# A change to a kernel

A Trainium2 kernel in raw Bass. Each change is traced through the code before it is run; then its result is given, and at the end why.

## The inputs

From the reference program:

~~~python
D_MODEL = 1024
BATCH = 1
SEQ = 256
DEPTH = 2
DEC_BATCH = 8
DEC_SEQ = 4
PAST_LEN = 256
PAGE_SIZE = 128
N_HEADS = 8
HEAD_DIM = D_MODEL // N_HEADS
IDX_HEADS = 8
IDX_DIM = 64
IDX_TOPK = 256
IDX_QBLOCK = 64
ATTN_SCALE = HEAD_DIM ** -0.5
ATTN_SPLITS = (N_HEADS * HEAD_DIM,
               2 * N_HEADS * HEAD_DIM,
               3 * N_HEADS * HEAD_DIM,
               3 * N_HEADS * HEAD_DIM + IDX_HEADS * IDX_DIM,
               3 * N_HEADS * HEAD_DIM + IDX_HEADS * IDX_DIM + IDX_DIM)
ATTN_IN = 3 * N_HEADS * HEAD_DIM + IDX_HEADS * IDX_DIM + IDX_DIM + IDX_HEADS
GM_CHUNK = 128
GM_WIDTH = D_MODEL
GM_GROUPS = 8
GM_GROUP_DIM = GM_WIDTH // GM_GROUPS
D_FF = 2816
N_EXPERTS = 8
TOP_K_EXPERTS = 2
D_FF_EXPERT = 3584
N_ATTN_LAYERS = (DEPTH + 1) // 2
N_GMLP_LAYERS = DEPTH // 2
EPS = 1e-6
NEG = -1e30
kernel_name = 'dsa_gmlp_hybrid_step'
~~~

The reference program's inputs, by name, type and shape:

~~~text
x_prompt: float32 [1, 256, 1024]
x_sample: float32 [8, 4, 1024]
cache_k: float32 [1, 20, 128, 8, 128]
cache_v: float32 [1, 20, 128, 8, 128]
cache_kidx: float32 [1, 20, 128, 64]
page_table: int32 [8, 2]
norm_mix: float32 [2, 1024]
norm_ffn: float32 [2, 1024]
attn_w_in: float32 [1, 1024, 3656]
attn_g_q: float32 [1, 128]
attn_g_k: float32 [1, 128]
attn_g_kidx: float32 [1, 64]
attn_w_out: float32 [1, 1024, 1024]
gm_w_in: float32 [1, 1024, 2048]
gm_ln_g: float32 [1, 1024]
gm_ln_b: float32 [1, 1024]
gm_w_s: float32 [1, 8, 128, 128]
gm_b_s: float32 [1, 8, 128]
gm_w_out: float32 [1, 1024, 1024]
ffn_w_gate: float32 [1, 1024, 2816]
ffn_w_up: float32 [1, 1024, 2816]
ffn_w_down: float32 [1, 2816, 1024]
moe_w_router: float32 [1, 1024, 8]
moe_w_gate: float32 [1, 8, 1024, 3584]
moe_w_up: float32 [1, 8, 1024, 3584]
moe_w_down: float32 [1, 8, 3584, 1024]
~~~

## The kernel

This version passes the check below. Parts that the changes do not touch are left out, as marked.

~~~python
import itertools
from contextlib import ExitStack
import concourse.bass as bass
from concourse import mybir
from concourse.alu_op_type import AluOpType as ALU
F32 = mybir.dt.float32
F32R = mybir.dt.float32r
I32 = mybir.dt.int32
ACT = mybir.ActivationFunctionType
AX = mybir.AxisListType
P = 128
D = 1024
KD = D // P
NP = 256
NSEQ, TS = 8, 4
NS = NSEQ * TS
T = NP + NS
ROWS = [P, P, NS]
H, HD = 8, 128
IH, ID = 8, 64
PAST = 256
PAGES = PAST // P
# ... lines 23 to 27 left out
CH = 512
# ... lines 29 to 31 left out
EPS = 1e-6
NEG = -1e30
MARK = -3e38
MARKED = -2e38
SCALE = HD ** -0.5
# ... lines 37 to 42 stand in the diff
WD = 3
GATE, UP, DOWN = range(3)
HALF = SLOT // 2
BODY = []
# ... lines 47 to 55 left out
class Bank:
# ... lines 57 to 59 left out
    def add(self, name, consumer):
        self.index[name] = len(self.order)
        self.order.append(consumer)
    def ap(self, name):
        return self.banks[self.index[name] % len(self.banks)]
    def full(self, name):
        return self.full_sem, self.index[name] + 1
    def freed(self, name):
        n = self.index[name]
        who = self.order[n]
        return self.freed_sem[who], self.order[:n + 1].count(who)
    def free_sem(self, name):
        return self.freed_sem[self.order[self.index[name]]]
    def room(self, engine, name):
        n = self.index[name] - len(self.banks)
        if n >= 0:
            who = self.order[n]
            engine.wait_ge(self.freed_sem[who], self.order[:n + 1].count(who))
def build(nc, a, out):
    ctx = ExitStack()
    def sem(name):
        return ctx.enter_context(nc.semaphore(name))
    def sb(name, shape, dt=F32, stack=None):
        return (stack or ctx).enter_context(nc.sbuf_tensor(name, shape, dt))
    def both(name, shape, stack=None):
# ... lines 85 to 98 left out
    ident = sb("ident", [P, P])
    ones = sb("ones", [P, P])
    upper = sb("upper", [P, P])
    iota = sb("iota", [P, P])
    epst = sb("epst", [P, 1])
    trunk = ExitStack()
    xT = sb("xT", [P, KD, T], stack=trunk)
    hT, hT_r = both("hT", [P, KD, T], trunk)
    bmask = sb("bmask", [NS, NSEQ], stack=trunk)
    rep4 = sb("rep4", [TS, NS], stack=trunk)
    gT = sb("gT", [P, 35], stack=trunk)
# ... lines 110 to 112 left out
    hE, hE_r = both("hE", [P, KD, T], early)
# ... lines 114 to 119 left out
    rep8 = sb("rep8", [IH, P], stack=early)
    small = sb("small", [35, P], stack=early)
    assert TS * NSEQ + TS + 4 + 2 * P >= SEL0 + H * NS
    selm = sb("selm", [P, 2, NS], stack=early)
    rep32 = sb("rep32", [NS, P], stack=early)
    wi = sb("wi", [P, 2, IH], stack=early)
    wiT = sb("wiT", [IH, NS], stack=early)
    selw = sb("selw", [P, 2, NS], stack=early)
# ... lines 128 to 140 left out
    xin = ktok
    hN = big[:, 0:KD * T].rearrange("p (k t) -> p k t", k=KD)
# ... lines 143 to 163 left out
    pt_i = sb("pt_i", [1, NSEQ * PAGES], I32, stack=early)
    under = ExitStack()
    tok = sb("tok", [P, 3, D], stack=under)
    qz = sb("qz", [P, H * NSEQ, NS], stack=under)
# ... lines 168 to 173 left out
    hL, hL_r = both("hL", [P, KD, T], dense)
# ... lines 175 to 244 left out
    banks = [ctx.enter_context(nc.psum_tensor(f"bank{i}", [P, 512], F32)) for i in range(8)]
    a_full, a_act, a_dve = sem("a_full"), sem("a_act"), sem("a_dve")
    b_full, b_act, b_dve = sem("b_full"), sem("b_act"), sem("b_dve")
    A = Bank(banks[0:6], a_full, {"act": a_act, "dve": a_dve})
# ... lines 249 to 260 stand in the diff
    kt_free, part_used = sem("kt_free"), sem("part_used")
    v_head, v_tail, v_used, o_used = (sem(n) for n in ("v_head", "v_tail", "v_used", "o_used"))
    pair_ok, stat_zero, stat_head = (sem(n) for n in ("pair_ok", "stat_zero", "stat_head"))
    qz_ok = sem("qz_ok")
    stored, kv_stored = sem("stored"), sem("kv_stored")
    ln_ok, lnroot, ws_ok, wsS_ok = (sem(n) for n in ("ln_ok", "lnroot", "ws_ok", "wsS_ok"))
    mk_ok, mix_ok, ln_bad = (sem(n) for n in ("mk_ok", "mix_ok", "ln_bad"))
    moe_zero, neg_m1, ex_ok, sel_ok, items_ok = (sem(n) for n in ("moe_zero", "neg_m1", "ex_ok", "sel_ok", "items_ok"))
    d_head, d_tail, p_tail, d_used = (sem(n) for n in ("d_head", "d_tail", "p_tail", "d_used"))
    h_head, h_tail, hh_head, hh_tail = (sem(n) for n in ("h_head", "h_tail", "hh_head", "hh_tail"))
    q_head, q_tail, q_used = sem("q_head"), sem("q_tail"), sem("q_used")
    usq_ok, usum_ok, r_ok, rk_ok, silu_ok, prod_ok, gelu_ok = (sem(n) for n in
        ("usq_ok", "usum_ok", "r_ok", "rk_ok", "silu_ok", "prod_ok", "gelu_ok"))
    late_ok = sem("late_ok")
    ss_zero, ss_ok, ssum_ok, rroot, uT_ok, wrg_ok = (sem(n) for n in
        ("ss_zero", "ss_ok", "ssum_ok", "rroot", "uT_ok", "wrg_ok"))
    t_full, pg_full, ga_full, sc_full = (sem(n) for n in ("t_full", "pg_full", "ga_full", "sc_full"))
    ro_full, xgr_ok = sem("ro_full"), sem("xgr_ok")
    wcol_zero, wcol_ok, ix_full, to_ok, from_ok, w_ok, y_out = (sem(n) for n in
        ("wcol_zero", "wcol_ok", "ix_full", "to_ok", "from_ok", "w_ok", "y_out"))
    x_set, z_set, xg_in, z_in, xtok_in = (sem(n) for n in ("x_set", "z_set", "xg_in", "z_in", "xtok_in"))
    gathers, scatters = sem("gathers"), sem("scatters")
    heTh_ok, xgh_ok, hoh_ok, yh_ok = (sem(n) for n in ("heTh_ok", "xgh_ok", "hoh_ok", "yh_ok"))
    sg_ok, he_ok, heT_ok, xg_ok, pickT_ok, y_ok, pick_ok, sc_ok = (sem(n) for n in
        ("sg_ok", "he_ok", "heT_ok", "xg_ok", "pickT_ok", "y_ok", "pick_ok", "sc_ok"))
    SCORES = {3 + g: g for g in range(6)}
# ... lines 287 to 294 stand in the diff
        A.add(("qi", p), "act" if p % 2 == 0 else "dve")
    A.add("ki", "dve")
    A.add("wi", "dve")
# ... lines 298 to 309 stand in the diff
        elif n == 2:
            A.add("isel", "dve")
        elif n in SCORES:
# ... lines 313 to 415 left out
    def w3(name, n=CH, k=KD, ring=ring):
        return ring[slot[name]][:, 0:k * n].rearrange("p (k f) -> p k f", k=k)
# ... lines 418 to 440 left out
        return w3(tile, width, ring=ring)[:, :, P * q:P * q + P]
# ... lines 442 to 448 left out
    def value_heads(n):
        return vh[:, (n + 2) % NV, :]
    def of_pair(g, pg, e, part, bank=None):
# ... lines 452 to 485 left out
    x_prompt, x_sample = a["x_prompt"][0], a["x_sample"].rearrange("b t d -> (b t) d")
# ... lines 487 to 497 left out
    N_STORED = 0
    def rows_of(pair, m):
        return pair[0][P * m:P * m + P, :] if m < 2 else pair[1]
# ... lines 501 to 515 stand in the diff
                    pg = sp.value_load(pt_i[0:1, j:j + 1], min_val=0, max_val=n_pool - 1)
                    sp.dma_start(kip[:, j, 0, :], a["cache_kidx"][0][bass.ds(pg, 1), :, :].rearrange("o s d -> (o s) d"))\
                      .then_inc(kip_in, 16)
            if n == RING - 1:
                sp.wait_ge(*A.full(("is", 5)))
                sp.wait_ge(*A.freed("wrep"))
                sp.wait_ge(*A.freed("isel"))
            if name == ("vp", 3):
                for group, pair, rows in (("v", o_v, tok), ("kt", o_k, ktok)):
                    for half in range(2):
                        sp.wait_ge(*A.freed((group, 2, half)))
                    for m in range(3):
                        sp.dma_start(rows_of(pair, m), rows[0:ROWS[m], m, :]).then_inc(kv_stored, 16)
            s, got = n % RING, w_in[n % RING]
            if name == "qi":
                sp.dma_start(tile_cols(s, CH), cols(w_att, QI0, CH)).then_inc(got, 16)
            elif name == "kiwi":
                t = tile_cols(s, SMALLW)
                sp.dma_start(t[:, :, 0:ID], cols(w_att, KI0, ID)).then_inc(got, 16)
                sp.dma_start(t[:, :, ID:2 * ID], cols(w_att, KI0, ID)).then_inc(got, 16)
                sp.dma_start(t[:, :, 2 * ID:SMALLW], cols(w_att, WI0, IH)).then_inc(got, 16)
            elif name[0] in ("q", "k", "v"):
                c0 = {"q": Q0, "k": K0, "v": V0}[name[0]] + CH * name[1]
                sp.dma_start(tile_cols(s, CH), cols(w_att, c0, CH)).then_inc(got, 16)
            elif name[0] in ("kp", "vp"):
                for j in range(2 * PAGES):
                    pg = sp.value_load(pt_i[0:1, 4 * name[1] + j:4 * name[1] + j + 1], min_val=0, max_val=n_pool - 1)
                    src = cache[name[0]][bass.ds(pg, 1), :, :].rearrange("o s c -> (o s) c")
                    sp.dma_start(ring[s][:, D * j:D * j + D], src).then_inc(got, 16)
            elif name[0] == "wo":
                sp.dma_start(tile_cols(s, CH), cols(w_o, CH * name[1], CH)).then_inc(got, 16)
            elif name[0] in ("fg", "fu"):
                w = w_fg if name[0] == "fg" else w_fu
                width = min(CH, DFF - CH * name[1])
                sp.dma_start(tile_cols(s, width), cols(w, CH * name[1], width)).then_inc(got, 16)
# ... lines 551 to 556 left out
            elif name[0] in ("gv", "gu"):
                c0 = (D if name[0] == "gv" else 0) + CH * name[1]
                sp.dma_start(tile_cols(s, CH), cols(w_gi, c0, CH)).then_inc(got, 16)
            elif name[0] == "go":
                sp.dma_start(tile_cols(s, CH), cols(w_go, CH * name[1], CH)).then_inc(got, 16)
        def expert_tile(e, g, kind, c):
            s, got = expert_slot(g), w_in[expert_slot(g)]
            if kind != DOWN:
                w = a["moe_w_gate" if kind == GATE else "moe_w_up"][0]
                src = w[bass.ds(e, 1), :, CH * c:CH * c + CH].rearrange("o (k p) f -> p (o k) f", p=P)
                sp.dma_start(tile_cols(s, CH), src).then_inc(got, 16)
# ... lines 568 to 572 left out
        for g, (kind, c) in enumerate(PRO + BODY):
            if g < RING:
                sp.wait_ge(*stream[N0 + g - RING][1])
            else:
                sp.wait_ge(q_tail, U0 + 2 * (g - RING + 1))
            expert_tile(c // NCH, g, kind, c % NCH)
        sp.wait_ge(items_ok, 1)
        last_item = sp.value_load(cnt_i[0:1, 0:1], min_val=E - 1, max_val=ITEMS - 1)
        def expert_body(i, tiles):
            for t, (kind, c) in enumerate(tiles):
                g = len(PRO) + t
                sp.wait_ge(q_tail, i * HI + (U0 + 2 * (g - RING + 1)))
                expert_tile((i + c // NCH) % E, g, kind, c % NCH)
        with sp.Fori(1, last_item) as i:
# ... lines 587 to 589 left out
    def _(pool):
# ... lines 591 to 595 left out
        def memsets(*pairs):
            for t, v in pairs:
                last = nc.gpsimd.memset(t, v)
            link(last)
# ... lines 600 to 606 stand in the diff
        last.then_inc(zeros, 1)
        memsets((rep8[:], 0.0), (selm4[:], 0.0), (rep32[:], 0.0), (rep4[:], 0.0), (bmask[:], 1.0),
                (vmask3[:], 1.0), (upper[:], 1.0))
        select(rep8[:].rearrange("k (j h t) -> k j h t", j=4, h=IH), ALU.not_equal, 1.0, 0,
# ... lines 611 to 621 left out
        nc.gpsimd.iota(iota[:], [[1, P]], base=0, channel_multiplier=0,
                       allow_small_or_imprecise_dtypes=True).then_inc(const, 1)
        pool.wait_ge(kip_in, 16 * NSEQ * PAGES)
        nc.gpsimd.tensor_copy(kip[:, :, 1, :], kip[:, :, 0, :]).then_inc(kip2_ok, 1)
        def tail_of(n):
            pool.wait_ge(d_head, n + 1)
            nc.gpsimd.tensor_tensor(in_tile(n, ring_r), in_tile(n), its_heads(n).bitcast(F32), ALU.subtract)\
# ... lines 629 to 641 stand in the diff
        pool.wait_ge(smask_ok, 2)
        select(sc0[:], ALU.is_ge, NEG, 0, [[-1, P]], 1)
        select(sc1[:], ALU.is_ge, NEG, P, [[-1, NP]], 1).then_inc(masked, 1)
        pool.wait_ge(*A.freed("wrep"))
# ... lines 646 to 711 left out
    def _(act):
# ... lines 713 to 718 left out
        def copy(dst, src):
            return nc.scalar.activation(dst, src, ACT.Copy)
        def store(dst, src):
            nonlocal N_STORED
            N_STORED += 1
            act.dma_start(dst, src).then_inc(stored, 16)
        split = [0]
        def heads_before(stop):
            while split[0] < stop:
# ... lines 728 to 732 left out
                copy(its_heads(n), in_tile(n)).then_inc(d_head, 1)
                split[0] += 1
        def h_heads(ready, seen, src=hL):
            for c in range(KD):
# ... lines 737 to 761 stand in the diff
            act.wait_ge(*A.full(("qi", p)))
            bank = A.ap(("qi", p))
            for j in range(2):
                h, r = 2 * p + j, slice(ID * j, ID * j + ID)
                copy(qiz[r, h, :], bank[r, 0:T])
                last = copy(qix[r, :, h, :], bank[r, NP:T].rearrange("p (b t) -> p b t", t=TS))
            last.then_inc(a_act, 1)
        take_qi(0)
        act.wait_ge(*B.full(("ssq", 0)))
        nc.scalar.activation(rt[:], B.ap(("ssq", 0))[:, 0:T], ACT.Sqrt, bias=epst[:, 0:1], scale=1.0 / D)\
# ... lines 772 to 774 left out
        h_heads(h_ready, 0, hN)
# ... lines 776 to 779 left out
        nc.scalar.activation(rt[:], B.ap("kissq")[:, 0:T], ACT.Sqrt, scale=1.0 / P).then_inc(b_act, 1)
        heads_before(3)
        for q in range(4):
            act.wait_ge(*A.full(("kipt", q)))
            copy(kipT[:, 4 * q:4 * q + 4, :], A.ap(("kipt", q))[:].rearrange("p (a s) -> p a s", a=4)).then_inc(a_act, 1)
        def take_indexer(n):
            if n == 0:
# ... lines 787 to 789 left out
                copy(kitok[0:NS, 2, :], kio[0:NS, 2, 0:ID]).then_inc(a_act, 1)
                for g in range(2):
                    act.wait_ge(*A.full(("iss", g)))
                    nc.scalar.activation(rls[:, g, :], A.ap(("iss", g))[:, 0:WS], ACT.Relu, scale=ID ** -0.5)\
                      .then_inc(a_act, 1)
            elif n in SCORES:
                g = SCORES[n]
                act.wait_ge(h_tail, KD)
                act.wait_ge(*A.full(("is", g)))
                nc.scalar.activation(rl[:, g, :], A.ap(("is", g))[:], ACT.Relu, scale=ID ** -0.5).then_inc(a_act, 1)
        for n in range(17):
# ... lines 801 to 806 left out
            if n >= 1:
# ... lines 808 to 811 left out
                nc.scalar.activation(rt2[:, j % 2, :], B.ap(("qkn", j))[:, 0:T], ACT.Sqrt, bias=epst[:, 0:1],
                                     scale=1.0 / HD).then_inc(b_act, 1)
# ... lines 814 to 820 left out
        for m in range(3):
            act.wait_ge(*A.full(("v", m, 0)))
            copy(tok[0:ROWS[m], m, 0:CH], A.ap(("v", m, 0))[0:ROWS[m], :]).then_inc(a_act, 1)
        for m in range(3):
            act.wait_ge(*A.full(("kt", m, 0)))
            copy(ktok[0:ROWS[m], m, 0:CH], A.ap(("kt", m, 0))[0:ROWS[m], :]).then_inc(a_act, 1)
# ... lines 827 to 833 left out
        def take_kt(n):
# ... lines 835 to 837 left out
            copy(KT[:, n % 2, 0:4, :], A.ap(("ktr", n, 0))[:].rearrange("p (h s) -> p h s", h=4)).then_inc(a_act, 1)
        def value_head(n):
            act.wait_ge(*arrived_at["vp", n // 4])
            if n >= NV:
                act.wait_ge(v_used, n - NV + 1)
            copy(value_heads(n), value_page(n)).then_inc(v_head, 1)
        def take_pair(i):
# ... lines 845 to 847 left out
            copy(so_sb[:, i % 2, 0:CH], A.ap(("ov", i, 0))[:]).then_inc(a_act, 1)
        take_kt(0)
        value_head(0)
        for b in range(NSEQ):
# ... lines 852 to 854 left out
            if 1 <= b <= NU:
# ... lines 856 to 859 left out
                copy(PT[:, u % 2, :], A.ap(("pt", u))[:]).then_inc(a_act, 1)
            if 2 * b + 2 < NPG:
                take_kt(2 * b + 2)
            if 2 <= b <= NU + 1:
                u = b - 2
                act.wait_ge(*A.full(("o", u)))
                hs, i = unit_heads[u], unit_tile[u]
                nh = len(hs)
                copy(hT[:, hs[0]:hs[0] + nh, P * i:P * i + P],
# ... lines 869 to 877 stand in the diff
            bank = A.ap(("spt", g))
            act.wait_ge(*A.full(("spt", g)))
            copy(own[:, P * g:P * g + P], bank[0:NS, 2 * P:3 * P])
            for pg in range(PAGES):
                for e in range(2):
                    last = copy(of_pair(g, pg, e, 0), of_pair(g, pg, e, 0, bank))
            last.then_inc(stat_head, 1)
        for n in range(3, NPG):
            value_head(n)
# ... lines 887 to 890 left out
        copy(so_rows, B.ap("so")[:, 0:2 * P]).then_inc(b_act, 1)
        act.wait_ge(*B.full("sot"))
        copy(hT[:, :, NP:T], B.ap("sot")[:, 0:H * NS].rearrange("p (h q) -> p h q", h=H)).then_inc(b_act, 1)
        def hidden_head(f):
            act.wait_ge(prod_ok, f + 1)
            copy(hh[:, f, :], hhl[:, f, :]).then_inc(hh_head, 1)
# ... lines 897 to 929 left out
        nc.scalar.activation(rk[0:NS, 2:3], sums[0:NS, T + 2 * E:T + 2 * E + 1], ACT.Sqrt, bias=epst[0:NS, 0:1],
                             scale=1.0 / D)
        nc.scalar.activation(rt[:], sums[:, 0:T], ACT.Sqrt, bias=epst[:, 0:1], scale=1.0 / D).then_inc(b_act, 1)
        for half in range(2):
            heads_before(GV0 + QU * half + QU + WD)
            for m in range(3):
# ... lines 936 to 938 left out
                nc.scalar.activation(gv[0:r, m, CH * half:CH * half + CH], A.ap(("gv", m, half))[0:r, :], ACT.Gelu,
                                     scale=rk[0:r, m:m + 1]).then_inc(a_act, 1)
        for q in range(2):
            act.wait_ge(*A.full(("wst", q)))
            copy(wsT[:, 4 * q:4 * q + 4, :], A.ap(("wst", q))[:].rearrange("p (g i) -> p g i", g=4)).then_inc(a_act, 1)
# ... lines 944 to 981 left out
        for m in range(3):
            for half in range(2):
                act.wait_ge(*A.full(("ho", m, half)))
                r = ROWS[m]
                nc.scalar.activation(token_rows(m, 0)[:, CH * half:CH * half + CH], A.ap(("ho", m, half))[0:r, :], ACT.Copy,
                                     scale=rtok[0:r, m:m + 1]).then_inc(hoh_ok, 1)
# ... lines 988 to 1024 left out
        def act_body(i, tiles):
            halves = 2 * len(tiles)
            last = tiles is LAST
            for p in range(3, halves if last else halves + 3):
# ... lines 1029 to 1037 left out
                if p == TURN_PICK + 2 and last:
                    act.wait_ge(pg_full, 1)
                    copy(pickT[:, 0:T], banks[7][:, 0:T]).then_inc(pickT_ok, 1)
# ... lines 1041 to 1049 left out
            for half in range(2):
                part = slice(CH * half, CH * half + CH)
                if last:
                    copy(ysbh[:, part], banks[4 + half][:]).then_inc(yh_ok, 1)
# ... lines 1054 to 1064 left out
    def _(dve):
# ... lines 1066 to 1072 left out
        def tails_before(stop):
            while split[0] < stop:
                n = split[0]
                dve.wait_ge(d_head, n + 1)
                v.tensor_tensor(in_tile(n, ring_r), in_tile(n), its_heads(n).bitcast(F32), ALU.subtract)\
                 .then_inc(d_tail, 1)
                split[0] += 1
        def h_tail_of(c):
            turned[0] += 1
            dve.wait_ge(h_head, turned[0])
            v.tensor_tensor(hL_r[:, c, :], hL[:, c, :], hT_r[:, c, :].bitcast(F32), ALU.subtract).then_inc(h_tail, 1)
# ... lines 1084 to 1090 stand in the diff
            if m == 0:
                v.tensor_copy(rt[:], usq[:, 0, :]).then_inc(usum_ok, 1)
            else:
# ... lines 1094 to 1107 stand in the diff
        link(v.tensor_scalar(madd_t[:], vmask[:], 1.0, -NEG, ALU.subtract, ALU.mult))
        dve.wait_ge(sq_act, 1)
        link(v.tensor_tensor(hT[:, 0:4, :], hT[:, 0:4, :], hT[:, 4:8, :], ALU.add))
        link(v.tensor_tensor(hT[:, 0:2, :], hT[:, 0:2, :], hT[:, 2:4, :], ALU.add))
        v.tensor_tensor(hT[:, 0, :], hT[:, 0, :], hT[:, 1, :], ALU.add).then_inc(sq_dve, 1)
        dve.wait_ge(zeros, 1)
        def take_qi(p):
            dve.wait_ge(*A.full(("qi", p)))
            bank = A.ap(("qi", p))
# ... lines 1117 to 1120 left out
            last.then_inc(a_dve, 1)
        take_qi(1)
        dve.wait_ge(*B.freed(("ssq", 0)))
        v.scalar_tensor_tensor(out=kieps[:], in0=rt[:], scalar=EPS * P, in1=rt[:], op0=ALU.mult, op1=ALU.mult)\
         .then_inc(kieps_ok, 1)
        dve.wait_ge(kieps_ok, 1)
        link(v.reciprocal(rt[:], rt[:]))
# ... lines 1128 to 1133 stand in the diff
                               op0=ALU.mult, op1=ALU.mult).then_inc(a_dve, 1)
        dve.wait_ge(*A.full("wi"))
# ... lines 1136 to 1144 stand in the diff
        def take_sample_scores():
            dve.wait_ge(*A.full("isel"))
            v.tensor_copy(scs[:], A.ap("isel")[0:NS, 0:WS]).then_inc(a_dve, 1)
            dve.wait_ge(*A.freed("isel"))
            link(v.tensor_tensor(scs[:, PAST:WS], scs[:, PAST:WS], vmask[:], ALU.mult))
            link(v.tensor_tensor(scs[:, PAST:WS], scs[:, PAST:WS], madd_t[:], ALU.add))
        def scores():
            for i, scx in ((0, sc0), (1, sc1)):
                w = P * (i + 1)
                per = CH // w
                for h in range(IH):
# ... lines 1156 to 1159 left out
                    if h == 0:
                        ins = v.tensor_scalar(scx[:], src, wi[:, i, h:h + 1], None, ALU.mult)
# ... lines 1162 to 1171 left out
        def rounds():
# ... lines 1173 to 1185 left out
            v.tensor_scalar(sc0[:], sc0[:], MARKED, NEG, ALU.is_gt, ALU.mult).then_inc(smask_ok, 1)
            v.tensor_scalar(sc1[:], sc1[:], MARKED, NEG, ALU.is_gt, ALU.mult).then_inc(smask_ok, 1)
            link(v.tensor_scalar(scs[:], scs[:], MARKED, NEG, ALU.is_gt, ALU.mult))
            link(v.tensor_tensor(scs[:, PAST:WS], scs[:, PAST:WS], madd_t[:], ALU.min))
            v.tensor_copy(madd_s[:, 0:PAST], scs[:, 0:PAST])
            link(v.tensor_scalar(scs[:, PAST:WS], scs[:, PAST:WS], NEG, None, ALU.subtract))
            own = madd_s[:, PAST:PAST + NS].rearrange("p (b t) -> p b t", t=TS)
            link(v.tensor_tensor(own, scs[:, PAST:WS].unsqueeze(1).broadcast_to([NS, NSEQ, TS]),
                                 bmask[:].unsqueeze(2).broadcast_to([NS, NSEQ, TS]), ALU.mult))
            v.tensor_scalar(madd_s[:, PAST:PAST + NS], madd_s[:, PAST:PAST + NS], NEG, None, ALU.add).then_inc(mk_ok, 1)
            yield
        choosing = itertools.chain(scores(), rounds())
        for n in range(16):
            dve.wait_ge(*B.freed(("qkn", n)))
            link(v.reciprocal(rt2[:, n % 2, :], rt2[:, n % 2, :]))
            dst, g = (qT, 32) if n < 8 else (kT, 33)
            v.scalar_tensor_tensor(out=dst[:, n % 8, :], in0=A.ap(("qk", n))[:, 0:T], scalar=gT[:, g:g + 1],
                                   in1=rt2[:, n % 2, :], op0=ALU.mult, op1=ALU.mult).then_inc(a_dve, 1)
            if n == 2:
                take_sample_scores()
            for _ in range(0 if n < 4 else 1 if n < 9 else 2):
                next(choosing, None)
        for _ in choosing:
            pass
        for name, dst in (("v", tok), ("kt", ktok)):
            for m in range(3):
                r = ROWS[m]
                dve.wait_ge(*A.full((name, m, 1)))
                v.tensor_copy(dst[0:r, m, CH:D], A.ap((name, m, 1))[0:r, :]).then_inc(a_dve, 1)
        def softmax_in(u, rows, nh, w, bank, mask, freed=a_dve):
            half = sm[0:rows, u % 2, 0:nh * w].rearrange("p (h w) -> p h w", h=nh)
            if u >= 2:
                dve.wait_ge(*A.full(("pt", u - 2) if u - 2 < NU else ("spt", u - 2 - NU)))
# ... lines 1219 to 1226 left out
        def softmax_out(u, rows, nh, w, half):
            dve.wait_ge(exp_ok, u + 1)
            link(v.reciprocal(st[0:rows, 2 * (u % 2) + 1, 4:4 + nh], st[0:rows, 2 * (u % 2) + 1, 0:nh]))
            v.tensor_tensor(half, half, st[0:rows, 2 * (u % 2) + 1, 4:4 + nh].unsqueeze(2).broadcast_to([rows, nh, w]),
                            ALU.mult).then_inc(p_ok, 1)
        def take_kt(n):
# ... lines 1233 to 1235 left out
            v.tensor_copy(KT[:, n % 2, 4:8, :], A.ap(("ktr", n, 1))[:].rearrange("p (h s) -> p h s", h=4))\
             .then_inc(a_dve, 1)
        def value_tail(n):
            dve.wait_ge(v_head, n + 1)
            v.tensor_tensor(value_page(n, ring_r), value_page(n), value_heads(n).bitcast(F32), ALU.subtract)\
             .then_inc(v_tail, 1)
        def take_pair(i):
# ... lines 1243 to 1245 left out
            v.tensor_copy(so_sb[:, i % 2, CH:D], A.ap(("ov", i, 1))[:]).then_inc(a_dve, 1)
# ... lines 1247 to 1249 left out
        for b in range(NSEQ):
            if b == NSEQ - 1:
                dve.wait_ge(*A.full("mrep"))
                v.tensor_copy(maddr[:], A.ap("mrep")[:, 0:PAST + NS]).then_inc(a_dve, 1)
# ... lines 1254 to 1263 left out
        dve.wait_ge(*A.freed("mrep"))
        halves = []
        for g in range(2):
            dve.wait_ge(*B.full(("ss", g)))
# ... lines 1268 to 1276 stand in the diff
            for pg in range(PAGES):
                for e in range(2):
                    last = v.tensor_tensor(of_pair(g, pg, e, 1), of_pair(g, pg, e, 0, A.ap(("spt", g))),
                                           of_pair(g, pg, e, 0).bitcast(F32), ALU.subtract)
            last.then_inc(a_dve, 1)
        for n in range(3, NPG):
            value_tail(n)
# ... lines 1284 to 1286 left out
        def residual(name, m):
            dve.wait_ge(*A.full((name, m)))
            v.tensor_tensor(xT[:, m, :], xT[:, m, :], A.ap((name, m))[:, 0:T], ALU.add).then_inc(a_dve, 1)
# ... lines 1290 to 1304 left out
        for f in range(NFB):
# ... lines 1306 to 1308 left out
            v.tensor_tensor(sg[:, f % 2, :], A.ap(("fg", f))[:, 0:T], rt[:], ALU.mult).then_inc(a_dve, 1)
# ... lines 1310 to 1313 left out
            v.tensor_tensor(hhl[:, f, :], A.ap(("fu", f))[:, 0:T], rt[:], ALU.mult).then_inc(a_dve, 1)
            dve.wait_ge(*A.freed(("fu", f)))
            dve.wait_ge(silu_ok, f + 1)
            v.tensor_tensor(hhl[:, f, :], hhl[:, f, :], sg[:, f % 2, :], ALU.mult).then_inc(prod_ok, 1)
# ... lines 1318 to 1335 left out
        v.tensor_tensor(wrg[:], wr[:], gT[:, 24:32].unsqueeze(2).broadcast_to([P, KD, E]), ALU.mult).then_inc(wrg_ok, 1)
# ... lines 1337 to 1543 left out
    def _(pe):
        mm = nc.tensor.matmul
        tr = nc.tensor.transpose
# ... lines 1547 to 1559 left out
        def project(group, tile, col, ready, rhs=hT, k=KD, width=P, ncols=T):
            A.room(pe, group)
            for c in range(k):
                if ready is not None:
                    pe.wait_ge(ready[0], ready[1] + c)
                last = mm(A.ap(group)[0:width, 0:ncols], tile[:, c, col:col + width], rhs[:, c, 0:ncols],
                          start=(c == 0), stop=(c == k - 1))
            last.then_inc(a_full, 1)
        def spare(bank, left, right, times):
            for _ in range(times):
                mm(bank[:], left, right, start=True, stop=True)
# ... lines 1571 to 1576 left out
        def project_split(group, n, tails, ready=None, heads=hT_r):
# ... lines 1578 to 1580 left out
            for c in range(KD):
                if ready is not None:
                    pe.wait_ge(h_tail, ready + c)
# ... lines 1584 to 1586 left out
            last.then_inc(a_full, 1)
        def to_tokens(group, src, m, half, ready):
# ... lines 1589 to 1593 left out
            last.then_inc(a_full, 1)
        def project_tokens_split(name, half, n0, tails, seen=None):
            for m in range(3):
                A.room(pe, (name, m, half))
            for q in range(QU):
                pe.wait_ge(*its_tails_ready(n0 + q))
                if seen is not None:
                    pe.wait_ge(h_tail, seen + 2 * q + 2)
                w_h, w_l = its_heads(n0 + q), in_tile(n0 + q, ring_r)
                for m in range(3):
                    tokens = slice(P * m, P * m + ROWS[m])
                    for j in range(2):
                        c = 2 * q + j
                        read, last = three(A.ap((name, m, half))[0:ROWS[m], :], w_h[:, j, :], w_l[:, j, :],
                                           hT_r[:, c, tokens], tails[:, c, tokens],
                                           c == 0, c == KD - 1, False)
                    if q == QU - 1:
# ... lines 1611 to 1630 stand in the diff
                mm(B.ap(("ssq", 0))[:, 0:T], ones[:], hT[:, 0, :], start=True, stop=True).then_inc(b_full, 1)
        weights("kiwi")
        kw = w3("kiwi", SMALLW)
        project("ki", kw, 0, None, hE)
        A.room(pe, "wi")
        for m in range(2):
            for c in range(KD):
                mm(A.ap("wi")[:, IH * m:IH * m + IH], hE[:, c, P * m:P * m + P], kw[:, c, 2 * ID:SMALLW],
                   start=(c == 0), stop=(c == KD - 1))
        for c in range(KD):
            last = mm(A.ap("wi")[0:IH, 64:64 + NS], kw[:, c, 2 * ID:SMALLW], hE[:, c, NP:T],
                      start=(c == 0), stop=(c == KD - 1))
        last.then_inc(a_full, 1)
        B.room(pe, "kissq")
        pe.wait_ge(kieps_ok, 1)
        mm(B.ap("kissq")[:, 0:T], ident[:], kieps[:], start=True, stop=False)
        pe.wait_ge(kisq_ok, 1)
        mm(B.ap("kissq")[:, 0:T], ones[:], kisq[:], start=False, stop=True).then_inc(b_full, 1)
        pe.wait_ge(kip2_ok, 1)
        for q in range(4):
            A.room(pe, ("kipt", q))
            for j in range(4):
# ... lines 1653 to 1664 stand in the diff
                    last = tr(A.ap("kio")[0:ROWS[m], P * m:P * m + P], kiT[:, P * m:P * m + ROWS[m]], ident[:])
                last.then_inc(a_full, 1)
                pe.wait_ge(*A.freed(("qi", 2)))
                pe.wait_ge(*A.freed(("qi", 3)))
                for g in range(2):
                    A.room(pe, ("iss", g))
                    for j in range(4):
# ... lines 1672 to 1674 left out
                        pe.wait_ge(*A.freed(("kipt", b // 2)))
# ... lines 1676 to 1678 left out
                    last.then_inc(a_full, 1)
                return
            if n == 2:
                A.room(pe, "isel")
                pe.wait_ge(*A.freed("wrep"))
# ... lines 1684 to 1686 left out
                last.then_inc(a_full, 1)
            if n in SCORES:
# ... lines 1689 to 1697 left out
                last.then_inc(a_full, 1)
        def head_ssq(n):
            B.room(pe, ("qkn", n))
            pe.wait_ge(qsq, n + 1)
            mm(B.ap(("qkn", n))[:, 0:T], ones[:], sq2[:, n % 2, :], start=True, stop=True).then_inc(b_full, 1)
# ... lines 1703 to 1715 left out
        def keys_turn(n):
            weights(("kp", n // 4))
            page = ring[slot[("kp", n // 4)]][:, D * (n % 4):D * (n % 4) + D]
            for q in range(2):
# ... lines 1720 to 1723 left out
                last.then_inc(a_full, 1)
# ... lines 1725 to 1747 left out
        for b in range(NSEQ):
            if b == NSEQ - 1:
                A.room(pe, "mrep")
                pe.wait_ge(mk_ok, 1)
                mm(A.ap("mrep")[:, 0:PAST + NS], rep32[:], madd_s[:], start=True, stop=True).then_inc(a_full, 1)
            if b < NU:
# ... lines 1754 to 1758 left out
                last.then_inc(a_full, 1)
            keys_turn(2 * b + 1)
            keys_dot(2 * b)
            if 1 <= b <= NU:
# ... lines 1763 to 1767 left out
                last.then_inc(a_full, 1)
# ... lines 1769 to 1771 left out
            if 2 <= b <= NU + 1:
                u = b - 2
                A.room(pe, ("o", u))
                pe.wait_ge(*A.freed(("pt", u)))
                nk = unit_tile[u] + 1
                for j, h in enumerate(unit_heads[u]):
                    for kc in range(nk):
                        last = mm(A.ap(("o", u))[:, P * j:P * j + P], tok[:, kc, P * h:P * h + P],
                                  PT[:, u % 2, P * (nk * j + kc):P * (nk * j + kc) + P],
# ... lines 1781 to 1788 stand in the diff
            s = sm[:, (NU + g) % 2, :]
            for pg in range(PAGES):
                tr(A.ap(("spt", g))[:, P * pg:P * pg + P], s[:, P * pg:P * pg + P], ident[:])
            tr(A.ap(("spt", g))[0:NS, PAST:PAST + P], s[:, PAST:PAST + NS], ident[:]).then_inc(a_full, 1)
        B.room(pe, "so")
        so = B.ap("so")
        pe.wait_ge(*A.freed(("spt", 1)))
        def values_of_pair(i):
            outs = [A.ap(("ov", i, half))[:] for half in range(2)]
            for half in range(2):
                A.room(pe, ("ov", i, half))
            for n in range(4 * i, 4 * i + 4):
# ... lines 1801 to 1806 left out
                for half in range(2):
                    part = slice(CH * half, CH * half + CH)
                    last = mm(outs[half], left, value_page(n, ring_r)[:, part], start=False, stop=(n == 4 * i + 3))
                    if n == 4 * i + 3:
                        last.then_inc(a_full, 1)
# ... lines 1812 to 2084 left out
~~~

## The check

Each version is built for the chip and then run in the instruction-level simulator with its race detector on. The run must end, and the outputs must be finite and agree with the reference within bounds. A version can fail by a data race, a semaphore race, a deadlock, NaN or inf, wrong values, a read of memory that it has not written, or a refusal by the build. The simulator fills memory that was never written with NaN and refuses most reads of bytes that still belong to an earlier tile.

## Change 1, to the kernel above

~~~diff
--- before.py
+++ after.py
@@ -37,6 +37,8 @@
 MAXBLK = (T + P - 1) // P
 ITEMS = E * MAXBLK
 FAR = 1000.0
+PAR_AT = 2
+G_OF = (0, 16, 8, 24)
 QU = 4
 WRING = 4
 NV = 5
@@ -249,12 +251,12 @@
     B = Bank(banks[6:8], b_full, {"act": b_act, "dve": b_dve})
     w_in = [sem(f"w_in{i}") for i in range(RING)]
     x_in = [sem(f"x_in{i}") for i in range(3)]
+    warm, xc_ok = sem("warm"), sem("xc_ok")
     par_in, pt_in, kip_in, gm_in, wr_in, ws_in = (sem(n) for n in
         ("par_in", "pt_in", "kip_in", "gm_in", "wr_in", "ws_in"))
     const, zeros, chain, achain, pchain = (sem(n) for n in ("const", "zeros", "chain", "achain", "pchain"))
     sq_act, sq_dve, root, h_ready = (sem(n) for n in ("sq_act", "sq_dve", "root", "h_ready"))
     par_ok, kisq_ok, kiroot, kiT_ok, kip2_ok, kieps_ok = (sem(n) for n in ("par_ok", "kisq_ok", "kiroot", "kiT_ok", "kip2_ok", "kieps_ok"))
-    hg_ready = sem("hg_ready")
     score_ok, masked, smask_ok, selw_ok = (sem(n) for n in ("score_ok", "masked", "smask_ok", "selw_ok"))
     qsq, qroot, qk_ok = (sem(n) for n in ("qsq", "qroot", "qk_ok"))
     neg_ok, exp_ok, p_ok = (sem(n) for n in ("neg_ok", "exp_ok", "p_ok"))
@@ -287,8 +289,9 @@
     NU = 6
     unit_tile = [0, 0, 1, 1, 1, 1]
     unit_heads = [range(0, 4), range(4, 8), range(0, 2), range(2, 4), range(4, 6), range(6, 8)]
-    A.add("par", "dve")
     for c in range(KD):
+        if c == PAR_AT:
+            A.add("par", "act")
         A.add(("xt", c), "dve")
     B.add(("ssq", 0), "act")
     for p in range(4):
@@ -298,12 +301,12 @@
     B.add("kissq", "act")
     for q in range(4):
         A.add(("kipt", q), "act")
-    A.add("wrep", "dve")
     for n in range(16):
         A.add(("qk", n), "dve")
         if n:
             B.add(("qkn", n - 1), "act")
         if n == 0:
+            A.add("wrep", "dve")
             A.add("kio", "act")
             for g in range(2):
                 A.add(("iss", g), "act")
@@ -501,15 +504,14 @@
     block = ctx.enter_context(nc.Block())
     @block.sync
     def _(sp):
-        sp.dma_start(pt_i[0:1, :], a["page_table"].rearrange("(o b) n -> o (b n)", o=1)).then_inc(pt_in, 16)
-        for m in range(1, 3):
+        for m in range(3):
             src = x_prompt[P * m:P * m + P, :] if m < 2 else x_sample
             sp.dma_start(xin[0:ROWS[m], m, :], src).then_inc(x_in[m], 16)
         for n, (name, _) in enumerate(stream):
             if n >= RING:
                 sp.wait_ge(*stream[n - RING][1])
             if n == 1:
-                sp.wait_ge(par_in, 16 * 8)
+                sp.wait_ge(par_in, 16 * 6)
             if n == 3:
                 sp.wait_ge(pt_in, 16)
                 for j in range(NSEQ * PAGES):
@@ -600,7 +602,8 @@
         def select(t, op, fill, base, pattern, cm):
             return nc.gpsimd.affine_select(out=t, in_=t, compare_op=op, fill=fill, base=base, pattern=pattern,
                                            channel_multiplier=cm)
-        memsets((ident[:], 0.0), (ones[:], 1.0), (epst[:], EPS))
+        nc.gpsimd.memset(ones[:], 1.0).then_inc(warm, 1)
+        memsets((ident[:], 0.0), (epst[:], EPS))
         select(ident[:], ALU.not_equal, 1.0, 0, [[-1, P]], 1).then_inc(const, 1)
         for t in (qiz, qix):
             last = nc.gpsimd.memset(t[:], 0.0)
@@ -629,13 +632,13 @@
               .then_inc(p_tail, 1)
         for n in range(VQ0):
             tail_of(n)
+        pool.wait_ge(*A.freed(("kipt", 3)))
+        memsets((qz[:], 0.0))
         pool.wait_ge(score_ok, 2)
         select(sc0[:], ALU.is_ge, NEG, 0, [[-1, P]], 1)
         select(sc1[:], ALU.is_ge, NEG, P, [[-1, NP]], 1).then_inc(masked, 1)
         for n in range(VQ0, F0):
             tail_of(n)
-        pool.wait_ge(*A.freed(("kipt", 3)))
-        memsets((qz[:], 0.0))
         pool.wait_ge(*A.freed(("qk", H - 1)))
         nc.gpsimd.tensor_copy(qz[:, :, 0:TS].rearrange("p (h b) t -> p h b t", h=H),
                               qT[:, :, NP:T].rearrange("p h (b t) -> p h b t", t=TS)).then_inc(qz_ok, 1)
@@ -737,25 +740,30 @@
                 act.wait_ge(ready, seen + c + 1)
                 copy(hT_r[:, c, :], src[:, c, :]).then_inc(h_head, 1)
         start_counters(act, y_out)
-        act.dma_start(xin[:, 0, :], x_prompt[0:P, :]).then_inc(x_in[0], 16)
-        for r, w in enumerate((a["norm_mix"][0], a["norm_ffn"][0], a["norm_mix"][1], a["norm_ffn"][1])):
-            act.dma_start(small[8 * r:8 * r + 8, :], w.rearrange("(c p) -> c p", p=P)).then_inc(par_in, 16)
+        for r, w in enumerate((a["norm_mix"], a["norm_ffn"])):
+            act.dma_start(small[16 * r:16 * r + 16, :], w.rearrange("l (c p) -> (l c) p", p=P)).then_inc(par_in, 16)
         act.dma_start(small[32:33, :], a["attn_g_q"]).then_inc(par_in, 16)
         act.dma_start(small[33:34, :], a["attn_g_k"]).then_inc(par_in, 16)
         act.dma_start(small[34:35, 0:ID], a["attn_g_kidx"]).then_inc(par_in, 16)
         act.dma_start(small[34:35, ID:P], a["attn_g_kidx"]).then_inc(par_in, 16)
+        act.dma_start(pt_i[0:1, :], a["page_table"].rearrange("(o b) n -> o (b n)", o=1)).then_inc(pt_in, 16)
         def raw_heads(n, name, chunks, dst):
             for m in chunks:
                 act.wait_ge(*A.freed((name, m)))
-                nc.scalar.activation(dst[:, m, :], xT[:, m, :], ACT.Copy, scale=gT[:, 8 * n + m:8 * n + m + 1])\
+                nc.scalar.activation(dst[:, m, :], xT[:, m, :], ACT.Copy, scale=gT[:, G_OF[n] + m:G_OF[n] + m + 1])\
                   .then_inc(h_head, 1)
                 k = KD * (n - 1) + m
                 if k >= 2:
                     act.wait_ge(usum_ok, k - 1)
                 nc.scalar.activation(usq[:, m % 2, :], xT[:, m, :], ACT.Square).then_inc(usq_ok, 1)
-        act.wait_ge(*A.freed(("xt", 3)))
+        for c in range(KD):
+            if c == PAR_AT:
+                act.wait_ge(*A.full("par"))
+                copy(gT[:], A.ap("par")[:, 0:35]).then_inc(a_act, 1)
+            act.wait_ge(*A.full(("xt", c)))
+            copy(xT[:, c, :], A.ap(("xt", c))[:, 0:T]).then_inc(xc_ok, 1)
+        act.wait_ge(xc_ok, KD)
         nc.scalar.activation(hT[:, 0:4, :], xT[:, 0:4, :], ACT.Square)
-        act.wait_ge(*A.freed(("xt", KD - 1)))
         nc.scalar.activation(hT[:, 4:8, :], xT[:, 4:8, :], ACT.Square).then_inc(sq_act, 1)
         act.wait_ge(zeros, 1)
         def take_qi(p):
@@ -869,9 +877,9 @@
                      A.ap(("o", u))[:, 0:nh * P].rearrange("p (h t) -> p h t", h=nh)).then_inc(a_act, 1)
         act.wait_ge(stored, 16 * N_STORED)
         act.wait_ge(kv_stored, 16 * 6)
-        value_head(1)
         for g in range(2):
             exps(NU + g, P, 1, PAST + NS)
+        value_head(1)
         value_head(2)
         act.wait_ge(stat_zero, 1)
         for g in range(2):
@@ -1084,7 +1092,7 @@
         def raw_tail(n, m, heads):
             turned[0] += 1
             dve.wait_ge(h_head, turned[0])
-            v.scalar_tensor_tensor(out=hL_r[:, m, :], in0=xT[:, m, :], scalar=gT[:, 8 * n + m:8 * n + m + 1],
+            v.scalar_tensor_tensor(out=hL_r[:, m, :], in0=xT[:, m, :], scalar=gT[:, G_OF[n] + m:G_OF[n] + m + 1],
                                    in1=heads[:, m, :].bitcast(F32), op0=ALU.mult, op1=ALU.subtract).then_inc(h_tail, 1)
             k = KD * (n - 1) + m
             dve.wait_ge(usq_ok, k + 1)
@@ -1094,14 +1102,12 @@
                 dve.wait_ge(usum_ok, k)
                 v.tensor_tensor(rt[:], rt[:], usq[:, m % 2, :], ALU.add).then_inc(usum_ok, 1)
         start_counters(dve, q_tail)
-        dve.wait_ge(*A.full("par"))
-        v.tensor_copy(gT[:], A.ap("par")[:, 0:35]).then_inc(a_dve, 1)
         for c in range(KD):
             dve.wait_ge(*A.full(("xt", c)))
             if c == 0:
                 dve.wait_ge(*A.freed("par"))
-            v.tensor_scalar(hE[:, c, :], A.ap(("xt", c))[:, 0:T], gT[:, c:c + 1], None, ALU.mult).then_inc(hg_ready, 1)
-            v.tensor_copy(xT[:, c, :], A.ap(("xt", c))[:, 0:T]).then_inc(a_dve, 1)
+            dve.wait_ge(xc_ok, c + 1)
+            v.tensor_scalar(hE[:, c, :], A.ap(("xt", c))[:, 0:T], gT[:, c:c + 1], None, ALU.mult).then_inc(a_dve, 1)
         dve.wait_ge(const, 2)
         link(v.tensor_reduce(selm[:], selm4[:], AX.X, ALU.add))
         link(v.tensor_reduce(vmask[:], vmask3[:], AX.X, ALU.add))
@@ -1128,6 +1134,10 @@
         for c in range(KD):
             v.tensor_tensor(hN[:, c, :], hE[:, c, :], rt[:], ALU.mult).then_inc(h_ready, 1)
         take_qi(3)
+        dve.wait_ge(*A.full("wi"))
+        for c in range(KD):
+            dve.wait_ge(h_head, c + 1)
+            v.tensor_tensor(hE_r[:, c, :], hN[:, c, :], hT_r[:, c, :].bitcast(F32), ALU.subtract).then_inc(h_tail, 1)
         dve.wait_ge(*B.freed("kissq"))
         link(v.reciprocal(rt[:], rt[:]))
         v.scalar_tensor_tensor(out=kiT[:], in0=A.ap("ki")[:, 0:T], scalar=gT[:, 34:35], in1=rt[:],
@@ -1136,9 +1146,6 @@
         v.tensor_scalar(wi[:], A.ap("wi")[:, 0:2 * IH].rearrange("p (m h) -> p m h", m=2), IH ** -0.5, None, ALU.mult)
         v.tensor_scalar(wiT[:], A.ap("wi")[0:IH, 64:64 + NS], IH ** -0.5, None, ALU.mult).then_inc(a_dve, 1)
         dve.wait_ge(*A.freed("wi"))
-        for c in range(KD):
-            dve.wait_ge(h_head, c + 1)
-            v.tensor_tensor(hE_r[:, c, :], hN[:, c, :], hT_r[:, c, :].bitcast(F32), ALU.subtract).then_inc(h_tail, 1)
         dve.wait_ge(*A.full("wrep"))
         v.tensor_tensor(selw[:, 0, :], selm[:, 0, :], A.ap("wrep")[:, 0:NS], ALU.mult)
         v.tensor_tensor(selw[:, 1, :], selm[:, 1, :], A.ap("wrep")[:, 0:NS], ALU.mult).then_inc(a_dve, 1)
@@ -1268,9 +1275,9 @@
             half = softmax_in(NU + g, P, 1, PAST + NS, B.ap(("ss", g)), maddr[:], b_dve)
             softmax_max(NU + g, P, 1, half, B.freed(("ss", g)))
             halves.append(half)
-        value_tail(1)
         for g in range(2):
             softmax_out(NU + g, P, 1, PAST + NS, halves[g])
+        value_tail(1)
         value_tail(2)
         for g in range(2):
             dve.wait_ge(stat_head, g + 1)
@@ -1611,20 +1618,25 @@
                         last.then_inc(a_full, 1)
                 read.then_inc(d_used, 1)
         start_counters(pe, q_used)
+        pe.wait_ge(warm, 1)
+        spare(A.ap(("xt", 0))[:, 0:P], ones[:], ones[:], 12)
         pe.wait_ge(const, 1)
-        pe.wait_ge(par_in, 16 * 8)
-        tr(A.ap("par")[:, 0:35], small[:], ident[0:35, 0:35]).then_inc(a_full, 1)
         for m in range(3):
             pe.wait_ge(x_in[m], 16)
         for c in range(KD):
+            if c == PAR_AT:
+                pe.wait_ge(par_in, 16 * 6)
+                tr(A.ap("par")[:, 0:35], small[:], ident[0:35, 0:35]).then_inc(a_full, 1)
             A.room(pe, ("xt", c))
+            if c:
+                spare(A.ap(("xt", c))[:, 0:P], ones[:], ones[:], 1)
             for m in range(3):
                 r = ROWS[m]
                 last = tr(A.ap(("xt", c))[:, P * m:P * m + r], xin[0:r, m, P * c:P * c + P], ident[0:r, 0:r])
             last.then_inc(a_full, 1)
         weights("qi")
         for p in range(4):
-            project(("qi", p), w3("qi"), P * p, (hg_ready, 1) if p == 0 else None, hE)
+            project(("qi", p), w3("qi"), P * p, A.freed(("xt", 0)) if p == 0 else None, hE)
             if p == 1:
                 B.room(pe, ("ssq", 0))
                 pe.wait_ge(sq_dve, 1)
@@ -1653,12 +1665,12 @@
                 last = tr(A.ap(("kipt", q))[:, P * j:P * j + P],
                           kip[:, 4 * q + j, :, :].rearrange("p a d -> p (a d)"), ident[:])
             last.then_inc(a_full, 1)
-        A.room(pe, "wrep")
-        pe.wait_ge(*A.freed("wi"))
-        pe.wait_ge(const, 2)
-        mm(A.ap("wrep")[:, 0:NS], rep8[:], wiT[:], start=True, stop=True).then_inc(a_full, 1)
         def indexer(n):
             if n == 0:
+                A.room(pe, "wrep")
+                pe.wait_ge(*A.freed("wi"))
+                pe.wait_ge(const, 2)
+                mm(A.ap("wrep")[:, 0:NS], rep8[:], wiT[:], start=True, stop=True).then_inc(a_full, 1)
                 A.room(pe, "kio")
                 pe.wait_ge(*A.freed("ki"))
                 for m in range(3):
@@ -1781,8 +1793,8 @@
                                   start=(kc == 0), stop=(kc == nk - 1))
                 last.then_inc(a_full, 1)
         A.room(pe, ("spt", 0))
-        pe.wait_ge(v_head, 2)
-        spare(A.ap(("spt", 0)), value_heads(1)[:, 0:P], value_heads(1)[:, 0:CH], 12)
+        pe.wait_ge(v_head, 1)
+        spare(A.ap(("spt", 0)), value_heads(0)[:, 0:P], value_heads(0)[:, 0:CH], 13)
         for g in range(2):
             A.room(pe, ("spt", g))
             pe.wait_ge(p_ok, NU + g + 1)
~~~

### Trace

1. The hunks, in order.
 - Constants: `PAR_AT = 2`, `G_OF = (0, 16, 8, 24)`.
 - Semaphores: `warm` and `xc_ok` added, `hg_ready` removed.
 - Bank A order: `par` moves between `xt1` and `xt2`, and its consumer becomes act. `wrep` moves from before `qk0` to after it.
 - sp: `xin` chunk 0 is loaded here, the page-table load leaves, and `par_in` is expected at 96.
 - Pool: the `ones` memset comes first with `warm`. The `qz` memset moves before `score_ok`.
 - act: parameter loads are merged, it issues the page-table load, `gT` and `xT` are copied here, and `value_head(1)` moves later.
 - dve: `G_OF` in `raw_tail`; each `xt` leaves one `hE` write; the eight `hE_r` tails move before the `kissq` step; `value_tail(1)` moves later.
 - pe: `spare` matmuls, `par` transpose at c=2, qi0 waits on `a_dve`, the `wrep` matmul enters `indexer(0)`, and the late spare reads value head 0.

2. Parameter rows. `small[16*r:16*r+16]` takes both layers of one norm: mix0 in 0-7, mix1 in 8-15, ffn0 in 16-23, ffn1 in 24-31. The old `n` order was mix0, ffn0, mix1, ffn1, so `G_OF` gives 0, 16, 8, 24, which agrees. `gT[:, 24:32]` in `wrg` still means ffn1. DMA count: 2+4 = 6, so 96 is right on both waiters. Uses of `gT` in omitted lines cannot be checked.

3. Numbering of bank A, six banks. xt0=0, xt1=1, par=2, xt2..xt7=3..8, qi0..qi3=9..12, ki=13, wi=14, kipt0..3=15..18, qk0=19, wrep=20, kio=21, iss0=22, iss1=23, qk1=24, qk2=25, isel=26. `full` values are index+1. pe issues xt0, xt1, par, xt2 and so on, so `a_full` reaches 3 at par, as `A.full("par")` says.

4. Can xt5 or xt7 overwrite a bank in use? xt5 (index 6, bank 0) waits for xt0 freed, `a_dve >= 1`. The dve read there follows `dve.wait_ge(xc_ok, c + 1)`, so act's read is covered too. xt7 (index 8, bank 2) waits for par, `a_act >= 1`, which act's `gT` copy posts. The single spare comes after `A.room`, on the same engine as the transposes, and the transposes then fill columns 0:288. The twelve initial spares go to untouched bank 0 after `warm`, which covers the `ones` operand. Closed.

5. Is there a cycle at the start? dve at c=0 waits for `A.freed("par")`, `a_act >= 1`. act copies xt0 and xt1, then par. pe issues xt0, xt1 and par with no room wait (all indices below 6). No cycle. `gT` is written before dve reads it. qi0 at chunk c waits `a_dve >= 1 + c`, and the c-th increment now sits on the `hE` write itself. `xT` is read by the squares only after `act.wait_ge(xc_ok, KD)`. dve's reads and writes of `xT` come after its own `xc_ok` waits. Closed.

6. The moved tails write `hE_r`, which pe reads as `hE` for qi, ki and wi. `dve.wait_ge(*A.full("wi"))` stands before them and wi's last matmul is the last of those reads. dve's own `hN` products, which also read `hE`, post `h_ready`; the tails wait on `h_head`, which act posts only after `h_ready`. No reader is overtaken.

7. Does moving `wrep` on pe cause a deadlock? dve waits for `A.full("wrep")`, `a_full >= 21`. For that pe must first finish qk0, whose room is ki (index 13), freed by dve's `kiT` step. That step and all eight `h_tail` increments precede the `wrep` wait in dve's stream. The wrep room is wi (index 14), freed by `wiT`. No cycle appears in the printed lines.

8. Does dve free in the order of the list? `freed` returns `self.order[:n + 1].count(who)`. Counts for dve: xt0..7 give 8, qi1=9, qi3=10, ki=11, wi=12, qk0=13, wrep=14. dve's stream after wi is:
 `dve.wait_ge(*A.full("wrep"))` and the two `selw` products, the second with `.then_inc(a_dve, 1)`. Only afterwards does `for n in range(16)` reach the qk0 product with its `.then_inc(a_dve, 1)`.
 So value 13 is posted by wrep, and 14 by qk0. The list and the stream disagree. Before the change wrep was listed ahead of qk0, which matched this same dve order.

9. Who relies on 13? qk2 is index 25, bank 25 % 6 = 1; qk0 is 19 % 6 = 1. `room` for qk2 computes n=19, and waits `a_dve >= 13`, meant as qk0 freed. It is now met by the `selw` product. qk2's matmuls may then write bank 1 while dve has yet to read `A.ap(("qk", 0))[:, 0:T]`.

10. Does another wait cover it? The dve read of qk0 follows `B.freed(("qkn", 0))`, the act square root of what `head_ssq(0)` produces. `head_ssq(0)` waits `qsq >= 1`, which concerns the square and not dve's product. The tails of h and of the weights come from the eight dve steps before wrep and from Pool, none depending on dve's qk0 product. `indexer(1)` does nothing. The wait on `A.freed("wrep")`, now 14 and truly after qk0, stands only in `indexer(2)`, which issues isel (index 26) after qk2 (index 25). The qkn rooms are freed by act: qkn1 is B index 3 and needs only kissq. The `project_split` opening lines and the main qk loop are left out; the list order and the `room` convention fix their place, and no printed line supplies the missing edge.

11. Timing also points that way. Once the square-sum matmul of head 0 is issued, pe is free to start qk2. dve still needs that matmul, act's Sqrt, a reciprocal and the product. The Trainium skill's PSUM page says that TensorE writing while VectorE reads one bank and quadrant is a collision which the chip does not arbitrate, and its rule is to semaphore-guard PSUM by bank × quadrant (by bank is the simple version), not by address. Here the guard counts the wrong increment.

12. Remaining places. Later lists: after qk0 both orders have 14 increments, so qk1 (15) and later agree again. The exposure is confined to qk0. `value_head(1)` and `value_tail(1)` keep their order within each engine's value sequence; the late spare reads head 0, covered by `v_head >= 1`, and its bank is rewritten by spt0. The earlier `qz` memset no longer follows `score_ok`; what shares its bytes is in omitted lines, so that stays open.

13. Weighing. The freed count of qk0 is certainly wrong on every schedule, and it leaves pe's write of qk2 unordered against dve's read of qk0 in bank 1. If the overwrite wins, qk head 0 would also be wrong, but the race detector should meet the unordered pair first. The forecast is a data race, in PSUM bank 1.

Verdict before the run: it fails with a data race (chance of passing: 5 in 100).

### Result

The version failed with a data race.

~~~text
PsumBankConflict: PSUM bank conflict (core 0): DVE READ(bank1) and the earlier PE WRITE(bank1) both use PSUM bank 1, partitions 0-31, and nothing orders them: the earlier instruction is PE instruction #220 and engine DVE is only synchronized with PE instructions through #196.
Prior Instruction I-5093 :  PE Matmult out=[dt.float32@bank1_set:[[512, 128], [1, 288]]] in=[dt.float32r@hT_r_set+2016:[[2304, 128], [1, 288]], dt.float32r@ring2_r_set+3840:[[4096, 128], [1, 128]]] start_tensor_calc=False stop_tensor_calc=True tile_size=(128, 128) tile_position=(0, 0)  update:S[a_full]++1
Current Instruction I-3051 : DVE TensorScalarPtr wait:S[chain]>=8 out=[dt.float32@qT_set:[[2304, 128], [1, 288]]] in=[dt.float32@bank1_set:[[512, 128], [1, 288]], dt.float32@gT_set+32:[[35, 128], [1, 1]], dt.float32@rt2_set:[[576, 128], [1, 288]]] op0=AluOpType.mult reverse0=False op1=AluOpType.mult reverse1=False apply_transpose=False is_tensor_scalar_addr=False is_scalar_tensor_tensor=True is_tensor_tensor_scan=False negate_second_output=False  update:S[a_dve]++1
~~~

## Trying a fix

Steps 8 and 9 found this: the message's DVE READ(bank1) is the qT product of qk0 with gT column 32, and PE instruction #220 ends the qk2 group. The wait for a_dve 13 was met by the selw product. A repair must make dve free qk0 before wrep, as the list says; pe's issue order already agrees.

~~~diff
--- before.py
+++ after.py
@@ -1147,7 +1147,8 @@
         v.tensor_scalar(wiT[:], A.ap("wi")[0:IH, 64:64 + NS], IH ** -0.5, None, ALU.mult).then_inc(a_dve, 1)
         dve.wait_ge(*A.freed("wi"))
-        dve.wait_ge(*A.full("wrep"))
-        v.tensor_tensor(selw[:, 0, :], selm[:, 0, :], A.ap("wrep")[:, 0:NS], ALU.mult)
-        v.tensor_tensor(selw[:, 1, :], selm[:, 1, :], A.ap("wrep")[:, 0:NS], ALU.mult).then_inc(a_dve, 1)
+        def take_wrep():
+            dve.wait_ge(*A.full("wrep"))
+            v.tensor_tensor(selw[:, 0, :], selm[:, 0, :], A.ap("wrep")[:, 0:NS], ALU.mult)
+            v.tensor_tensor(selw[:, 1, :], selm[:, 1, :], A.ap("wrep")[:, 0:NS], ALU.mult).then_inc(a_dve, 1)
         def take_sample_scores():
             dve.wait_ge(*A.full("isel"))
@@ -1209,4 +1210,6 @@
             v.scalar_tensor_tensor(out=dst[:, n % 8, :], in0=A.ap(("qk", n))[:, 0:T], scalar=gT[:, g:g + 1],
                                    in1=rt2[:, n % 2, :], op0=ALU.mult, op1=ALU.mult).then_inc(a_dve, 1)
+            if n == 0:
+                take_wrep()
             if n == 2:
                 take_sample_scores()
~~~

The qk0 product now posts a_dve 13 and the second selw product posts 14, so the room of qk2 waits for the real read. The new risk is a cycle: dve needs the square root of qkn0 before it frees wrep. The printed waits on that release stand at isel, on Pool after the masks and on sp, all later, so none should close. A left-out user of selw, or the bytes under the earlier qz memset, could still show a hidden fault. Chance of passing: 80 in 100.

The patched version passed the check.

The run confirms the cure: `a_dve` 13 is now the qk0 product and 14 the second `selw` product, and the feared cycle did not show; the patched version was not run on a chip. It adds one order, `selw` after the qk0 product, which the list already asks for, and gives up only the early `selw`. The later `wrep` matmul stays. The word "must" above is too strict: putting `wrep` back before qk0, both in the list and on pe, would also make the counts agree with the dve stream, at the price of that hunk. No run tested the other hunks, such as the earlier `qz` memset, alone.

## Why change 1 failed

The rule comes from the code: `Bank.freed` returns `self.order[:n + 1].count(who)`, so each consumer must post its increments in `A.add` order. Before the change the list had `"wrep"` ahead of `("qk", 0)`, as the dve stream had, and that protected qk0. On a chip (not run) the overwrite could spoil head 0, and the Trainium skill's PUSM page, "PSUM — Partial Sum Buffer", adds that overlapping use of one bank and quadrant by TensorE and VectorE raises a collision.

The trace in hindsight. The forecast was right, and by the real cause. Step 8 decided it by setting the list counts against the dve stream, and step 9 found the victim; the patched version, which changes only the order of the two posts, bears out the counts. Step 10 is false in "stands only in `indexer(2)`": the same `A.freed("wrep")` wait is also in sp (`if n == RING - 1:`) and in Pool, though neither orders the qk2 matmul. Step 10 also rested on the left-out opening of `project_split` and the left-out main qk loop; the message settles that no edge for this pair hides there. The `qz` doubt in step 12 concerns omitted sharing of bytes; the patched version keeps that move, so its check passed with it, which says nothing of a chip.

To carry over. When a change moves an entry in a list whose per-consumer count gives semaphore values, write each consumer's increments in stream order beside the list order, and test every wait on those counts, in `room` or written out, against the post that now meets it.
